# A change to a kernel

A Trainium2 kernel in raw Bass. Each change is traced through the code before it is run; then its result is given, and at the end why.

## The inputs

From the reference program:

~~~python
D_MODEL = 1024
BATCH = 1
SEQ = 1024
DEPTH = 2
N_A_LAYERS = DEPTH // 2
N_B_LAYERS = DEPTH - N_A_LAYERS
CONV_WIDTH = 31
N_HEADS = 8
HEAD_DIM = D_MODEL // N_HEADS // 2
V_DIM = 2 * HEAD_DIM
QK_WIDTH = N_HEADS * 2 * HEAD_DIM
V_WIDTH = N_HEADS * V_DIM
D_FF = -(-(8 * D_MODEL) // (3 * 256)) * 256
Q_BLOCK = 128
EPS = 1e-6
kernel_name = "yoco_conformer_diffattn_alibi"
_drawn_inputs = setup_inputs
def setup_inputs(seed: int = 0) -> dict:
    key = jax.random.key(seed)
    ks = iter(jax.random.split(key, 32))
    f32 = jnp.float32
    def nrm(shape, scale):
        return jax.random.normal(next(ks), shape, f32) * scale
    def gain(shape):
        return 1.0 + nrm(shape, 0.02)
    D = D_MODEL
    return {
        "x": nrm((BATCH, SEQ, D), 1.0),
        "conv_norm_g": gain((N_A_LAYERS, D)),
        "pw1_w": nrm((N_A_LAYERS, D, 2 * D), D ** -0.5),
        "pw1_b": nrm((N_A_LAYERS, 2 * D), 0.02),
        "dw_w": nrm((N_A_LAYERS, CONV_WIDTH, D), CONV_WIDTH ** -0.5),
        "dw_b": nrm((N_A_LAYERS, D), 0.02),
        "conv_ln_g": gain((N_A_LAYERS, D)),
        "conv_ln_b": nrm((N_A_LAYERS, D), 0.02),
        "pw2_w": nrm((N_A_LAYERS, D, D), D ** -0.5),
        "pw2_b": nrm((N_A_LAYERS, D), 0.02),
        "kv_norm_g": gain((D,)),
        "w_k": nrm((D, QK_WIDTH), D ** -0.5),
        "w_v": nrm((D, V_WIDTH), D ** -0.5),
        "attn_norm_g": gain((N_B_LAYERS, D)),
        "w_q": nrm((N_B_LAYERS, D, QK_WIDTH), D ** -0.5),
        "lambda_q1": nrm((N_B_LAYERS, HEAD_DIM), 0.1),
        "lambda_k1": nrm((N_B_LAYERS, HEAD_DIM), 0.1),
        "lambda_q2": nrm((N_B_LAYERS, HEAD_DIM), 0.1),
        "lambda_k2": nrm((N_B_LAYERS, HEAD_DIM), 0.1),
        "subln_g": gain((N_B_LAYERS, V_DIM)),
        "w_o": nrm((N_B_LAYERS, V_WIDTH, D), V_WIDTH ** -0.5),
        "ffn_norm_g": gain((DEPTH, D)),
        "ffn_w1": nrm((DEPTH, D, D_FF), D ** -0.5),
        "ffn_w3": nrm((DEPTH, D, D_FF), D ** -0.5),
        "ffn_w2": nrm((DEPTH, D_FF, D), D_FF ** -0.5),
        "final_norm_g": gain((D,)),
    }
def setup_inputs(seed=0):
    import zlib
    import numpy as np
    out = dict(_drawn_inputs(seed))
    spreads = {}
    factors = {'conv_norm_g': 3.462,
     'pw1_b': 2.898,
     'conv_ln_g': 2.968,
     'conv_ln_b': 3.198,
     'kv_norm_g': 4.477,
     'attn_norm_g': 6.401,
     'lambda_k2': 4.003,
     'subln_g': 6.205,
     'ffn_norm_g': 2.88,
     'final_norm_g': 2.812}
    for name, (base, spread) in spreads.items():
        noise = np.random.default_rng([zlib.crc32(name.encode()), seed]).standard_normal(out[name].shape)
        drawn = base * np.exp(spread * noise) if base else spread * noise
        out[name] = __import__('jax').numpy.asarray(drawn.astype(out[name].dtype))
    for name, factor in factors.items():
        out[name] = (out[name] * factor).astype(out[name].dtype)
    return out
~~~

## The kernel

This version passes the check below. Parts that the changes do not touch are left out, as marked.

~~~python
import math
from contextlib import ExitStack
from dataclasses import dataclass
import concourse.bass as bass
from concourse import mybir
F32 = mybir.dt.float32
F32R = mybir.dt.float32r
F16 = mybir.dt.float16
ALU = mybir.AluOpType
ACT = mybir.ActivationFunctionType
AX_X = mybir.AxisListType.X
P = 128
D = 1024
T = 1024
HT = 512
KC = D // P
TB = T // P
F = 2816
FC = F // P
CW = 31
# ... lines 21 to 29 left out
LA, LB = 0, 1
# ... lines 31 to 75 left out
AGAIN = PW2A + KC
# ... lines 77 to 89 left out
HC = KC // 2
# ... lines 91 to 98 left out
DOWN_BANKS = ((2, 3, 6, 7), (4, 5, 0, 1))
def each(*adds):
    return [(n, *add) for n in range(HC) for add in adds]
DOWN_ADDS = (each(("sum", (0, 0))), each(("product", (0, 0))),
# ... lines 103 to 107 left out
HIDDEN_SUM = {D_22: T_4, D_S3: T_3, D_S2: T_2, D_S1: T_1}
# ... lines 109 to 111 left out
DRING = 6
# ... lines 113 to 115 left out
def ring_load(d):
    p, k = divmod(d, PAIRS)
    return list(RINGED).index(p) * PAIRS + k
LOAD_STEPS = [d for d in range(STEPS_D) if d // PAIRS != D_S3]
LOAD_SEMS = 8
def loads_through(d):
    g = LOAD_STEPS.index(d)
    return sum(2 if e // PAIRS == D_S2 else 1 for e in LOAD_STEPS[g % LOAD_SEMS:g + 1:LOAD_SEMS])
# ... lines 124 to 126 left out
def weight_sums(d):
    p, k = divmod(d, PAIRS)
    return sum(n * PAIRS for q, n in SUMS_OF.items() if q < p) + SUMS_OF[p] * (k + 1)
def adds_through(p, n=None):
    before = sum(len(a) for a in DOWN_ADDS[:p])
    if n is None:
        return before + len(DOWN_ADDS[p])
    return before + max(i for i, (m, what, _) in enumerate(DOWN_ADDS[p]) if m == n and what == "product") + 1
def ubank(q):
    return UBANKS[q % len(UBANKS)]
def slot(b):
    return (b if b < AGAIN else b + 2) % RING
def slot_before(b):
    return b - {AGAIN: 2, AGAIN + 1: 2, AGAIN + 2: 6, AGAIN + 3: 6}.get(b, RING)
def uslot(q):
    return (q + 2 * slot(TAIL)) % USLOTS
def down_slot(d):
    return uslot(ALL_PRODUCTS + d)
def turn_bank(i):
    return (4, 0, 4, 0, 4, 0, 2, 6)[i]
Y_BLOCKS = (4, 5, 6, 7, 0, 1, 2, 3)
LATE = KC - 2
BEHIND = LATE - 1
def pair(n, hf):
# ... lines 151 to 164 stand in the diff
    if b < F0A.block0:
        return 4 * KC - 2 + b - PW2A + 1
    if b < PW2B:
        return F0A.result0 + b - F0A.block0 + 1
# ... lines 169 to 176 left out
def square(v, k, hf=0):
    return v * KC + k if v < SUM_F1 else v * KC + 2 * k + hf
def sums_through(v, j):
    return sum(SUM_MATMULS[:v]) + j + 1
def squares_added(v, k, hf=0):
    return ADDED_UP.index(v) * (KC - 1) + (k if v < SUM_F1 else 2 * k - 1 + hf)
# ... lines 183 to 187 left out
TAPS0 = 16
VEC_BEHIND = 3
LAST_X = 3 * P
CONV_OPS = CW + 1
# ... lines 192 to 199 left out
LAST = HEADS - 1
ORDER = [(0, 2, 1, 3, 4, 5)] + [(0, 1, 2, 3, 4, 5)] * (HEADS - 2) + [(0, 2, 4, 1, 3, 5)]
RESULTS = [(n, LA) for n in range(4)] + [(n, LB) for n in range(4)] + [(n, hf) for n in range(4, KC) for hf in (LA, LB)]
STORED = HEADS - 2
# ... lines 204 to 234 left out
    for part in range(4):
# ... lines 236 to 247 left out
    for k, hf in OPERAND_AT.get((h, i), ()):
# ... lines 249 to 257 left out
def plan():
    bank, before, idle, holder = {}, {}, [0, 1, 6], {0: None, 1: None, 6: None}
# ... lines 260 to 277 left out
KB = 1024
X_AT = 0
S_AT = 32 * KB
G_AT = S_AT + 64 * KB
RAW_AT = G_AT + 48 * KB
W_AT = RAW_AT + 8 * KB
RSTD_AT = W_AT + 32 * KB
# ... lines 285 to 287 left out
def trunk(nc, a, out):
    with ExitStack() as ctx:
# ... lines 290 to 296 left out
        Sh = at("Sh", [P, 2, KC, HT], F32R, S_AT)
        Sl = at("Sl", [P, 2, KC, HT], F32R, S_AT + 32 * KB)
# ... lines 299 to 308 left out
        cvA = at("cvA", [P, KC, HT], F32, G_AT + 17 * KB)
# ... lines 310 to 320 left out
        cg = at("cg", [P, HT], F32, G_AT + 37 * KB)
        tap = at("tap", [P, TAP_BUFS, HT], F32, G_AT + 39 * KB)
        cacc = at("cacc", [P, HT], F32, RSTD_AT + 2 * KB)
# ... lines 324 to 332 left out
        p1, q6, u4, va = (at(n, [P, HT], F32, R_AT + (8 + 2 * i) * KB)[:, :]
                          for i, n in enumerate(("p1", "q6", "u4", "va")))
# ... lines 335 to 338 left out
        g_dram = nc.dram_tensor("g_dram", (FC, 2, P, HT), F32, kind="Internal").ap()
        t_dram = nc.dram_tensor("t_dram", (4, PAIRS, P, HT), F32, kind="Internal").ap()
# ... lines 341 to 353 left out
        ob = at("ob", [P, HT], F32, G_AT + 44 * KB)
        ojunk = at("ojunk", [P, 4, P], F32, G_AT + 46 * KB)
        raw = [at(f"raw{r}", [P, KC, P], F32, RAW_AT + r * 4 * KB) for r in range(2)]
        usum = at("usum", [P, HC, HT], F32, R_AT + 8 * KB)
# ... lines 358 to 363 stand in the diff
        sc1 = at("sc1", [P, T], F32, R_AT + 14 * KB)
        qS = at("qS", [P, T], F32, W_AT + 16 * KB)
        kS = at("kS", [P, T], F32, W_AT + 20 * KB)
        oback = at("oback", [P, 2, KC, HT], F32, S_AT + 32 * KB)
# ... lines 368 to 387 left out
        ps = nc.alloc_psum_tensor("ps", [P, 8, HT], F32)
        def col(name, k=0):
            return vec[:, bass.ds(VECS[name][0] + k, 1)]
        def added_up(v):
            return cacc if v in (SUM_LN_A, SUM_LN_B) else mu
# ... lines 393 to 433 left out
        conv_s = sem("conv_s")
        p_ok = sem("p_ok")
        cg_s = sem("cg_s")
        cg_ok = sem("cg_ok")
        cv_ok = sem("cv_ok")
# ... lines 439 to 562 left out
        def _(sp):
# ... lines 564 to 566 left out
            for n, (name, (at0, rows)) in enumerate(VECS.items()):
                src = a[name]
# ... lines 569 to 655 left out
            def hidden_load(d):
# ... lines 657 to 665 left out
                if p in HIDDEN_SUM:
                    sp.wait_ge(t_out[HIDDEN_SUM[p]], 16 * (u // 2 + 1))
                    src = t_dram[HIDDEN_SUM[p], k]
                else:
# ... lines 670 to 674 left out
                    src = g_dram[c, hf]
# ... lines 676 to 683 left out
            def second_layer():
# ... lines 685 to 687 left out
                for i in range(len(blocks)):
                    if i + 4 < len(blocks):
                        _, what, c, b = blocks[i + 4]
# ... lines 691 to 786 left out
        def _(pool):
# ... lines 788 to 794 left out
            def att_passed(h, r):
                if h >= HEADS:
                    return
                b = att_block(h, r)
                pool.wait_ge(raw_in[b % 2], 16 * (b // 2 + 1))
# ... lines 800 to 814 stand in the diff
            pool.wait_ge(s_lo, OP_F0B * KC)
            bt = bias[:, :]
            pool.iota(sc1[:, :], pattern=[[1, T]], base=-(T - P), channel_multiplier=-1,
                      allow_small_or_imprecise_dtypes=True).then_inc(bias_ok, 1)
            pool.wait_ge(bias_ok, 1)
            pool.tensor_scalar(bt, sc1[:, :], Q_SHIFT / QK_SCALE, 0.0, ALU.mult, ALU.add).then_inc(bias_ok, 1)
            def head_bias(h):
# ... lines 822 to 824 left out
                pool.tensor_scalar(bt, bt, 0.5, 0.0, ALU.mult, ALU.add).then_inc(bias_ok, 1)
                pool.wait_ge(bias_ok, 2 * h + 3)
                pool.affine_select(out=bias[:, T - P:T], in_=bias[:, T - P:T], compare_op=ALU.is_ge, fill=MASKED,
# ... lines 828 to 840 left out
        def _(act):
            def squares(v, n, src, ready, value, hf=0):
# ... lines 843 to 845 left out
                if v in ADDED_UP:
                    dst = buf[:, (j - 1) % 2 if v < SUM_F1 else j % 2, :]
                    if n == 0:
                        dst = added_up(v)[:, :] if v < SUM_F1 else acc1[:, hf, :]
# ... lines 850 to 853 left out
                else:
                    dst = buf[:, j % 2, :]
                    if j >= 2:
                        act.wait_ge(sum_mm, sums_through(v, j - 2))
                act.activation(dst if len(src.shape) == 2 else by_block(dst), src, ACT.Square).then_inc(sq_ok, 1)
            def root(n, hf, v, j=0, bank=5):
                act.wait_ge(sum_mm, sums_through(v, j))
                act.activation(rstd[:, hf, :], ps[:, bank, :], ACT.Sqrt, bias=eps, scale=1.0 / D).then_inc(std_ok, 1)
            def hi(b):
# ... lines 863 to 874 left out
                act.activation(flat(ring_hi(b)), flat(raw[b % 2][:, 0:n, :]), ACT.Copy).then_inc(w_hi, 1)
            act.wait_ge(consts, 4)
            act.activation(spare, eps, ACT.Sqrt)
            for t in range(TB):
# ... lines 879 to 882 left out
                act.activation(xrs[:, t:t + 1], xss[:, t:t + 1], ACT.Sqrt, bias=eps, scale=1.0 / D).then_inc(xsd_ok, 1)
                if t == 3:
                    hi(0)
                    act.wait_ge(vec_ev, 3)
                    for k in range(KC):
                        act.wait_ge(xn_t, k + 1)
                        act.activation(Sh[:, LA, k, :], ps[:, k, :], ACT.Copy,
                                       scale=col("conv_norm_g", k)).then_inc(s_hi, 1)
                    hi(1)
            for k in range(KC):
                act.wait_ge(xn_t, KC + k + 1)
                act.activation(Sh[:, LB, k, :], ps[:, 4 + k % 4, :], ACT.Copy,
                               scale=col("conv_norm_g", k)).then_inc(s_hi, 1)
            def x_copies(q0):
                for q in range(q0, q0 + 4):
                    act.wait_ge(xr_t, q + 1)
                    act.activation(X(q % KC, q // KC), by_block(ps[:, 4 + q % 4, :]), ACT.Copy).then_inc(xr_ev, 1)
            def gate(n, hf):
                act.wait_ge(mm, 2 * pair(n, hf) + 1)
                q = pair(n, hf)
                if n:
                    act.wait_ge(u_ok, q - 1)
                act.activation(tmp[:, q % 2, :], ps[:, 2 * (q % 2), :], ACT.Sigmoid,
                               bias=col("pw1_b", KC + n)).then_inc(sig_ok, 1)
            def pad(n):
# ... lines 908 to 931 stand in the diff
            gate(0, LB)
            pad(0)
            hi(4)
# ... lines 935 to 940 left out
            x_copies(4)
            pad(1)
            hi(6)
# ... lines 944 to 983 stand in the diff
            def ln_square(hf, n):
                squares(SUM_LN_B if hf else SUM_LN_A, n, (cvB if hf else cvA)[:, n, :], xc_ok, KC * hf + n + 1)
            def ln_split(hf, n):
                c = (cvB if hf else cvA)[:, n, :]
                act.wait_ge(ln_t, KC * hf + n + 1)
                act.activation(c, c, ACT.Silu, bias=col("conv_ln_b", n), scale=col("conv_ln_g", n)).then_inc(ln_y, 1)
# ... lines 990 to 992 left out
                act.activation(Sh[:, LA, n, :], c, ACT.Copy).then_inc(s_hi, 1)
# ... lines 994 to 1007 left out
            hi(AGAIN + 1)
# ... lines 1009 to 1011 left out
            for n in range(KC):
                act.wait_ge(fx_ok, n + 1)
                act.activation(Sh[:, LA, n, :], tmp[:, n % 4, :], ACT.Copy, scale=col("ffn_norm_g", n)).then_inc(s_hi, 1)
# ... lines 1015 to 1018 left out
            act.activation(sq[:, 0, :], ps[:, 6, :], ACT.Sigmoid, bias=col("pw1_b", KC + BEHIND)).then_inc(sig_ok, 1)
            def ffn(f, beside):
                for i, (g, what, c, b) in enumerate(f.order()):
# ... lines 1022 to 1026 left out
                    for j, hf in enumerate(f.halves):
# ... lines 1028 to 1038 left out
                        elif what == "w3" and f is not F1:
                            act.wait_ge(g_ok, h + 1)
                            act.activation(G0h[:, c, :], tmp[:, 2 + c % 2, :], ACT.Copy).then_inc(hid_hi, 1)
# ... lines 1042 to 1053 left out
            for n in range(KC):
                hi(PW2B + n + 2)
                act.wait_ge(x_ok, KC + n + 1)
                act.activation(by_block(Sh[:, LB, n, :]), X(n, LB), ACT.Copy,
                               scale=col("ffn_norm_g", n)).then_inc(s_hi, 1)
                squares(SUM_F0B, n, X(n, LB), x_ok, KC + n + 1)
            root(3, LB, SUM_F0B)
            def att_high(hf, n, f):
                act.wait_ge(add_ok, f.last_added(n, 0) + 1)
                act.activation(by_block(Sh[:, hf, n, :]), X(n, hf), ACT.Copy).then_inc(s_hi, 1)
# ... lines 1064 to 1079 left out
            def att_split(h, r):
# ... lines 1081 to 1086 left out
                act.activation(flat(Wh[SLOT[r]]), flat(raw[b % 2]), ACT.Copy).then_inc(w_hi, 1)
            def wo_split(n):
# ... lines 1089 to 1099 left out
                act.activation(flat(Wh[n % 4][:, 0:size, :]), flat(raw[b % 2][:, 0:size, :]), ACT.Copy).then_inc(w_hi, 1)
# ... lines 1101 to 1151 left out
            def row(h, i):
                t, last = TB * h + i, h == LAST
# ... lines 1154 to 1220 left out
            for n in range(KC):
                for hf in F1.halves:
                    act.wait_ge(wo_ev, 2 * KC + 2 * n + hf + 1)
                    act.activation(by_block(Sh[:, hf, n, :]), X(n, hf), ACT.Copy,
                                   scale=col("ffn_norm_g", KC + n)).then_inc(s_hi, 1)
# ... lines 1226 to 1231 left out
            def sum_parts():
                for k in range(HC):
                    for to, hf in ((tv[1], LA), (tv[2], LB)):
                        act.activation(by_block(to[:, k, :]), X(k, hf), ACT.Copy,
                                       scale=col("ffn_norm_g", KC + k)).then_inc(t_e, 1)
# ... lines 1237 to 1240 left out
            def up_high(u, j):
# ... lines 1242 to 1251 left out
                src = {A11: raw[0][:, 0:HC, :], A12: raw[0][:, HC:KC, :], A22: raw[1][:, HC:KC, :],
# ... lines 1253 to 1285 left out
            def y_square(t):
# ... lines 1287 to 1291 left out
                act.activation(xrs[:, t:t + 1], yss[:, t:t + 1], ACT.Sqrt, bias=eps, scale=1.0 / D).then_inc(ysd_ok, 1)
            for d in range(STEPS_D):
# ... lines 1294 to 1304 left out
                act.activation(flat(Uh[down_slot(d)]), flat(down_weights(d)), ACT.Copy).then_inc(dw_hi, 1)
# ... lines 1306 to 1314 left out
                act.activation(Dh[d % GRING][:, :], hidden_chunk(d), ACT.Copy).then_inc(dg_hi, 1)
                if p == D_11 + 1 and 4 <= d % PAIRS < 4 + HC:
# ... lines 1317 to 1320 left out
                    act.activation(usum[:, n, :], ps[:, DOWN_BANKS[0][n], :], ACT.Copy).then_inc(p1_ok, 1)
# ... lines 1322 to 1324 left out
            def y_square_first(t):
# ... lines 1326 to 1330 left out
                act.activation(ybias[:, j:j + 1], yfirst[:, j:j + 1], ACT.Identity, bias=eps,
                               scale=1.0 / D).then_inc(yfirst_ok, 1)
            def y_square_last(t):
# ... lines 1334 to 1339 left out
                act.activation(xrs[:, t:t + 1], yss[:, t:t + 1], ACT.Sqrt, bias=ybias[:, j:j + 1],
                               scale=1.0 / D).then_inc(ysd_ok, 1)
# ... lines 1342 to 1350 left out
        def _(dve):
            def lo(b):
                if b >= BLOCKS:
                    return
                n = down_size(b)
                dve.wait_ge(w_hi, b + 1)
                dve.tensor_tensor(flat(ring_lo(b)), flat(raw[b % 2][:, 0:n, :]), flat(ring_hi(b)).bitcast(F32),
                                  ALU.subtract).then_inc(w_lo, 1)
            def add_square(v, n, hf=0):
# ... lines 1360 to 1363 left out
                dve.tensor_tensor(to, to, buf[:, j % 2, :], ALU.add).then_inc(acc_ok, 1)
            def recip(n, hf):
                dve.wait_ge(std_ok, n + 1)
                dve.reciprocal(rstd[:, hf, :], rstd[:, hf, :]).then_inc(rstd_ok, 1)
            def x_scaled(t):
# ... lines 1369 to 1373 left out
                dve.tensor_scalar(xn[:, t % 4, :], xrow[:, t, :], xrs[:, t:t + 1], None, ALU.mult).then_inc(xn_ok, 1)
            def x_low(hf, k):
                dve.wait_ge(s_hi, KC * hf + k + 1)
                dve.scalar_tensor_tensor(Sl[:, hf, k, :], ps[:, 4 + k % 4 if hf else k, :], col("conv_norm_g", k),
                                         Sh[:, hf, k, :].bitcast(F32), ALU.mult, ALU.subtract).then_inc(s_lo, 1)
# ... lines 1379 to 1385 left out
            lo(0)
            for k in range(KC):
                x_low(LA, k)
            lo(1)
# ... lines 1390 to 1393 left out
            def glu(n, hf):
                q = pair(n, hf)
                dve.wait_ge(mm, 2 * q + 2)
                dve.wait_ge(sig_ok, q + 1)
# ... lines 1398 to 1429 stand in the diff
            dve.tensor_tensor(lpair[:, :, :], lamv[:, 0:4:2, :], lamv[:, 1:4:2, :], ALU.mult).then_inc(lam_s, 1)
            dve.wait_ge(lam_s, 1)
            dve.tensor_reduce(lsum, lpair[:, :, :], AX_X, ALU.add).then_inc(lam_s, 1)
# ... lines 1433 to 1450 stand in the diff
                        dve.wait_ge(lam_s, 4)
                        dve.tensor_scalar(neg_lam, neg_lam, -LAMBDA_INIT, None, ALU.add).then_inc(lam_s, 1)
                    if (n, i) in LOW_AT:
# ... lines 1454 to 1460 stand in the diff
            def ln_scale(hf, n):
                c = (cvB if hf else cvA)[:, n, :]
                dve.wait_ge(xc_ok, KC * hf + n + 1)
                dve.tensor_tensor(c, c, rstd[:, hf, :], ALU.mult).then_inc(ln_t, 1)
            def ln_low(hf, n):
                dve.wait_ge(s_hi, ((OP_LN_B if hf else OP_LN_A)) * KC + n + 1)
# ... lines 1467 to 1474 stand in the diff
                    add_square(SUM_LN_A, n - 1)
            add_square(SUM_LN_A, KC - 1)
            glu(KC - 1, LB)
            recip(0, LA)
# ... lines 1479 to 1481 left out
            for n in range(KC):
                ln_low(LA, n)
                if n in (4, 6):
                    lo(PW2A + n // 2 - 2)
            def pw2_out(hf, n):
                r = (F0A.result0 - 2 if hf == LA else F0B.result0) - KC + n
                dve.wait_ge(mm, r + 1)
                dve.scalar_tensor_tensor(X(n, hf), by_block(ps[:, n % 4, :]), col("pw2_b", n), X(n, hf),
                                         ALU.add, ALU.add).then_inc(x_ok, 1)
            for n in range(KC):
                if n < KC - 2:
                    lo(PW2A + n + 2)
# ... lines 1494 to 1496 left out
                if n == KC - 2:
                    lo(AGAIN)
            add_square(SUM_F0A, KC - 1)
            lo(AGAIN + 1)
            lo(F0A.block0)
            recip(1, LA)
            dve.wait_ge(rstd_ok, 2)
            for n in range(KC + 2):
                if n < KC:
                    if n >= 4:
                        dve.wait_ge(s_lo, OP_F0A * KC + n - 3)
                    dve.tensor_tensor(by_block(tmp[:, n % 4, :]), X(n, LA), by_block(rstd[:, LA, :]),
                                      ALU.mult).then_inc(fx_ok, 1)
                if n >= 2:
                    m = n - 2
                    dve.wait_ge(s_hi, OP_F0A * KC + m + 1)
                    dve.scalar_tensor_tensor(Sl[:, LA, m, :], tmp[:, m % 4, :], col("ffn_norm_g", m),
                                             Sh[:, LA, m, :].bitcast(F32), ALU.mult, ALU.subtract).then_inc(s_lo, 1)
                if n == 5:
                    lo(F0A.block0 + 1)
            def glu_behind():
                dve.wait_ge(mm, F0A.result0)
                dve.wait_ge(sig_ok, pair(BEHIND, LB) + 1)
                dve.scalar_tensor_tensor(upB[:, BEHIND, PAD:UP], ps[:, 7, :], col("pw1_b", BEHIND), sq[:, 0, :],
                                         ALU.add, ALU.mult).then_inc(u_ok, 1)
            def ffn(f, beside):
# ... lines 1523 to 1528 left out
                for i, (g, what, c, b) in enumerate(f.order()):
# ... lines 1530 to 1538 left out
                    for j, hf in enumerate(f.halves):
# ... lines 1540 to 1544 left out
                        if what == "w1" and not f.scaled:
                            dve.wait_ge(mm, f.result0 + r + 1)
                            if f is F1 and c:
                                dve.wait_ge(g_ok, h - 1)
                            dve.tensor_tensor(plain, ps[:, bank, :], rstd[:, hf, :], ALU.mult).then_inc(t1_ok, 1)
                        elif what == "w3" and f.scaled:
                            dve.wait_ge(mm, f.result0 + r + 1)
                            dve.wait_ge(silu_ok, h + 1)
                            dve.tensor_tensor(gated, ps[:, bank, :], plain, ALU.mult).then_inc(g_ok, 1)
                            left = g, c
                        elif what == "w3":
                            t = f.plain(g, c, j)
                            dve.wait_ge(mm, f.result0 + r + 1)
                            if f is F1 and c:
                                dve.wait_ge(g_st[hf], 16 * c)
                            dve.tensor_tensor(gated, ps[:, bank, :], rstd[:, hf, :], ALU.mult).then_inc(t3_ok, 1)
                            dve.wait_ge(t3_ok, t + 1)
                            dve.wait_ge(silu_ok, h + 1)
                            dve.tensor_tensor(gated, gated, plain, ALU.mult).then_inc(g_ok, 1)
                            if f is not F1:
                                left = g, c
                        elif what == "w2":
                            dve.wait_ge(mm, f.result0 + r + 1)
                            dve.tensor_tensor(X(c, hf), by_block(ps[:, bank, :]), X(c, hf), ALU.add).then_inc(add_ok, 1)
            def beside_f0a(i):
                if i == 0:
                    glu_behind()
                for s in range(STEPS * i, min(STEPS * (i + 1), KC * CONV_OPS)):
# ... lines 1573 to 1579 stand in the diff
                if SUM_AT <= i < SUM_AT + 4:
                    for n in range(max(2 * (i - SUM_AT), 1), 2 * (i - SUM_AT) + 2):
                        add_square(SUM_LN_B, n)
                if i == ROOT_AT:
# ... lines 1584 to 1592 left out
            def operand_low(op, hf, n, gain=None):
                dve.wait_ge(s_hi, op + 1)
                dve.scalar_tensor_tensor(by_block(Sl[:, hf, n, :]), X(n, hf), 1.0 if gain is None else gain,
                                         by_block(Sh[:, hf, n, :].bitcast(F32)), ALU.mult, ALU.subtract).then_inc(s_lo, 1)
            for n in range(KC):
                lo(PW2B + n + 2)
                pw2_out(LB, n)
                if n:
                    operand_low(OP_F0B * KC + n - 1, LB, n - 1, col("ffn_norm_g", n - 1))
# ... lines 1602 to 1604 left out
            operand_low(OP_F0B * KC + KC - 1, LB, KC - 1, col("ffn_norm_g", KC - 1))
# ... lines 1606 to 1631 left out
            def projected(h, m):
# ... lines 1633 to 1636 left out
                if m < 2:
                    dve.scalar_tensor_tensor(qS[:, cs], ps[:, BANK["p", h, m], :], Q_SHIFT, rstd[:, m % 2, :],
                                             ALU.mult, ALU.mult).then_inc(pj_ev, 1)
                else:
                    dve.tensor_tensor((kS, vS)[m // 2 - 1][:, cs], ps[:, BANK["p", h, m], :], rstd[:, m % 2, :],
                                      ALU.mult).then_inc(pj_ev, 1)
            def qk_low(h, hf):
                cs = slice(hf * HT, (hf + 1) * HT)
                for n, (lo, hi, st) in enumerate(((Ql, Qh, qS), (Kl, Kh, kS))):
                    dve.wait_ge(qk_hi, 4 * h + 2 * hf + n + 1)
                    dve.tensor_tensor(lo[:, cs], st[:, cs], hi[:, cs].bitcast(F32), ALU.subtract).then_inc(qk_lo, 1)
            def score_rows(t, c):
# ... lines 1649 to 1655 left out
                dve.tensor_tensor_reduce(sc1[:, 0:w] if c else sc0[:, t % 2, 0:w],
                                         flat(ps[:, 2 + 2 * c:4 + 2 * c, :])[:, 0:w], bias[:, b0:b0 + w],
                                         -QK_SCALE / Q_SHIFT, 3e38, ALU.add, ALU.min, negmax[:, m:m + 1]).then_inc(s_ev, 1)
            def att_weights(t):
# ... lines 1660 to 1666 left out
                dve.tensor_scalar(rlam, rowsum[:, m:m + 1], rr[:, 1:2], neg_lam, ALU.mult, ALU.mult).then_inc(att_s, 1)
                dve.wait_ge(att_s, 2 * t + 2)
                dve.scalar_tensor_tensor(p0, sc1[:, 0:w], rlam, p0, ALU.mult, ALU.add).then_inc(a_ok, 1)
# ... lines 1670 to 1683 left out
            def out_norm(h, i0, i1, turn):
# ... lines 1685 to 1688 left out
                dve.tensor_tensor(oss(h, i0, i1), oss(h, i0, i1), first_shares(h, i0, i1),
                                  ALU.mult).then_inc(orec_ok, 1)
                dve.wait_ge(orec_ok, 2 * turn + 2)
                dve.tensor_tensor(o, o, oss(h, i0, i1).unsqueeze(2).to_broadcast([P, i1 - i0, P]),
                                  ALU.mult).then_inc(o_ev, 1)
            def operand_low_part(k, hf):
                dve.wait_ge(o_hi, OPERAND_TURN[k, hf] + 1)
                dve.scalar_tensor_tensor(Sl[:, hf, k, :], ps[:, BANK["b", k, hf], :], sub_g,
                                         Sh[:, hf, k, :].bitcast(F32), ALU.mult, ALU.subtract).then_inc(o_lo, 1)
# ... lines 1698 to 1711 left out
            def row(h, i):
                t, last = TB * h + i, h == LAST
# ... lines 1714 to 1814 left out
            def up_low(u, j):
                q = PRODUCTS * u + j
                r = uslot(q)
                src = {A11: raw[0][:, 0:HC, :], A12: raw[0][:, HC:KC, :], A22: raw[1][:, HC:KC, :],
# ... lines 1819 to 1899 left out
            def down_sums(d):
# ... lines 1901 to 1905 left out
                w, one, two = draw[n % DRING][:, :, :], dkeep[0][k][:, :, :], dkeep[1][k][:, :, :]
# ... lines 1907 to 1961 left out
            def down_adds(p, i0, i1):
                done = adds_through(p - 1) if p else 0
                for i in range(i0, min(i1, len(DOWN_ADDS[p]))):
                    n, what, to = DOWN_ADDS[p][i]
# ... lines 1966 to 1969 left out
                    if done + i >= HC:
                        dve.wait_ge(dx_ok, done + i - HC + 1)
                    src = ps[:, DOWN_BANKS[p % 2][n], :] if what == "product" else usum[:, n, :]
                    if to == "sum":
                        dve.tensor_tensor(usum[:, n, :], src, usum[:, n, :], ALU.add).then_inc(dx_ok, 1)
                    else:
                        x = X(HC * to[0] + n, to[1])
                        dve.tensor_tensor(x, by_block(src), x, ALU.add).then_inc(dx_ok, 1)
            def y_row(t):
# ... lines 1979 to 1982 left out
                dve.scalar_tensor_tensor(yout[t][:, :], flat(ps[:, b0:b0 + 2, :]), xrs[:, t:t + 1],
                                         grow[:, :], ALU.mult, ALU.mult).then_inc(y_ok, 1)
# ... lines 1985 to 2004 left out
        def _(pe):
# ... lines 2006 to 2025 left out
            def dense(b, bank, src_h, src_l, chunks, free, value, ready=None):
                s = slot(b)
                pe.wait_ge(w_lo, b + 1)
                pe.wait_ge(free, value)
                for k in range(chunks):
                    if ready is not None:
                        ready(k)
                    ins = product(ps[:, bank, :], Wh[s][:, k, :], Wl[s][:, k, :], src_h[:, k, :], src_l[:, k, :],
                                  k == 0, k == chunks - 1)
                ins.then_inc(mm, 1)
# ... lines 2036 to 2042 left out
            def pw1_results(n, hf):
                ready = s_ready(hf * KC) if n == 0 else None
                for what in range(2):
                    if n == 0:
                        free, value = s_lo, KC * hf + 1 + what
                    else:
                        free, value = (u_ok if what else sig_ok), pair(n, hf) - 1
                    dense(gate_block(n) + what, 2 * (pair(n, hf) % 2) + what, Sh[:, hf], Sl[:, hf], KC, free, value, ready)
                    ready = None
                    yield what
            def x_raw(q0):
                for q in range(q0, q0 + 4):
                    hf, k = q // KC, q % KC
                    if q < 4:
                        pe.wait_ge(s_lo, 2 * KC)
                    else:
                        pe.wait_ge(xr_ev, q - 3)
                    for t in range(4):
# ... lines 2061 to 2070 stand in the diff
                          stop=n == KC - 1).then_inc(mean_mm, 1)
            def sum_up(v, hf=0, bank=5):
                pe.wait_ge(acc_ok, squares_added(v, KC - 1, hf))
                if v:
# ... lines 2075 to 2090 left out
            for n in range(1, LATE):
                for hf in (LA, LB):
                    if (n, hf) != (BEHIND, LB):
                        pw1_pair(n, hf)
                    if n < 3:
# ... lines 2096 to 2105 stand in the diff
            for n in range(KC):
                free, value = (u_ok, pair(LATE if n // 2 else KC - 1, LB) + 1) if n < 4 else (x_ok, n - 3)
                dense(PW2A + n, n % 4, Sh[:, LA], Sl[:, LA], KC, free, value, s_ready(OP_LN_A * KC) if n == 0 else None)
            def sum_beside(k):
# ... lines 2110 to 2116 stand in the diff
                    return first(r)
                r -= ring
                for g, what, c, b in f.order():
                    j = r - (b - f.block0) * f.nh
                    if 0 <= j < f.nh:
                        if what == "w1":
                            return (silu_ok, f.hidden(g, c, j) + 1) if f.scaled else (t1_ok, f.plain(g, c, j) + 1)
                        if what == "w3":
                            return (g_ok, f.hidden(g, c, j) + 1) if f.scaled else (t3_ok, f.plain(g, c, j) + 1)
                        return add_ok, f.added(g, c, j) + 1
            def both(f, op, first, i, g, what, c, b):
# ... lines 2128 to 2133 left out
                for k in range(chunks):
                    for m in range(3):
                        for j in f.halves:
                            if m == 0 and i == 0:
                                pe.wait_ge(s_lo, op * KC + f.nh * k + j + 1)
                            h, l = Sh[:, j, k, :], Sl[:, j, k, :]
# ... lines 2140 to 2143 left out
            def ffn(f, op, first, beside):
                for i, (g, what, c, b) in enumerate(f.order()):
# ... lines 2146 to 2256 left out
            def operand_turn(k, hf):
# ... lines 2258 to 2263 left out
                for j in range(4):
                    src = oback[:, hf, k, j * P:(j + 1) * P] if k < STORED else orow[:, 4 * hf + j, :]
# ... lines 2266 to 2455 left out
~~~

## The check

Each version is built for the chip and then run in the instruction-level simulator with its race detector on. The run must end, and the outputs must be finite and agree with the reference within bounds. A version can fail by a data race, a semaphore race, a deadlock, NaN or inf, wrong values, a read of memory that it has not written, or a refusal by the build. The simulator fills memory that was never written with NaN and refuses most reads of bytes that still belong to an earlier tile.

## Change 1, to the kernel above

~~~diff
--- before.py
+++ after.py
@@ -151,14 +151,22 @@
     return PAIRS1.index((n, hf))
 PAIRS1 = [(n, hf) for n in range(BEHIND) for hf in (LA, LB)] + [(n, LA) for n in range(BEHIND, KC)] + \
     [(n, LB) for n in range(LATE, KC)] + [(BEHIND, LB)]
-CONV_V, CONV_G = (0, 1, 3, 5, 7), (2, 4, 6)
-IN_BANKS = CONV_V[2:]
-LOW_AT = {(0, 16): 4, (0, 24): 5, (1, 16): 6, (1, 24): 7, (3, 16): 10, (3, 21): 11, (5, 2): 14, (5, 7): 15}
-GLU_AT = {(0, 8): (0, LB), (0, 28): (1, LA), (1, 8): (1, LB), (1, 20): (2, LA), (3, 14): (3, LB), (3, 30): (4, LA),
-          (5, 13): (6, LA), (5, 28): (7, LA), (7, 13): (6, LB)}
+SHARE = (0, 0, 17, 11, 13, 11, 12, 11)
+SHARED = tuple(n for n in range(KC) if SHARE[n])
 TAP_BUFS = 4
-def tap_slot(m, i):
-    return (m * (CW - 2) + i - 2) % TAP_BUFS
+LOW_AT = {(0, 16): 4, (0, 24): 5, (1, 16): 6, (1, 24): 7, (3, 15): 10, (3, 18): 11, (4, 16): 12, (4, 18): 13,
+          (5, 2): 14, (5, 5): 15}
+GLU_AT = {(0, 8): (0, LB), (0, 28): (1, LA), (1, 8): (1, LB), (1, 20): (2, LA), (2, 13): (3, LA), (3, 12): (3, LB),
+          (4, 13): (4, LB), (5, 11): (6, LA), (6, 6): (7, LA), (7, 4): (6, LB)}
+JOIN_AT = {(3, 4): 2, (6, 3): 5, (7, 3): 6}
+def shared_before(n):
+    return sum(SHARE[:n])
+def tap_slot(n, i):
+    return (shared_before(n) - 2 * SHARED.index(n) + i - 2) % TAP_BUFS
+def on_vector(hf, n):
+    return CW if hf else CW - SHARE[n]
+def vector_before(hf, n):
+    return sum(on_vector(0, m) + (1 if SHARE[m] else 0) for m in range(KC if hf else n)) + (CW * n if hf else 0)
 def results_through(b):
     if b < PW2A:
         return 2 * pair(b // 2, LA if b // 2 == BEHIND else LB) + b % 2 + 1
@@ -358,6 +366,7 @@
         Wh = [at(f"Wh{r}", [P, KC, P], F32R, W_AT + r * 8 * KB) for r in range(RING)]
         Wl = [at(f"Wl{r}", [P, KC, P], F32R, W_AT + r * 8 * KB + 4 * KB) for r in range(RING)]
         rstd = at("rstd", [P, 2, HT], F32, RSTD_AT)
+        parts = (rstd[:, 0, :], cacc[:, :])
         vS = at("vS", [P, T], F32, R_AT)
         bias = at("bias", [P, T], F16, R_AT + 4 * KB)
         sc0 = at("sc0", [P, 2, T], F32, R_AT + 6 * KB)
@@ -800,15 +809,16 @@
                 at0 = VECS["attn_norm_g" if r == Q_R else "kv_norm_g"][0]
                 g = vec[:, at0:at0 + KC].unsqueeze(2).to_broadcast([P, KC, P])
                 pool.tensor_tensor(raw[b % 2][:, :, :], raw[b % 2][:, :, :], g, ALU.mult).then_inc(raw_ok, 1)
-            for m, n in enumerate(CONV_G):
+            for m, n in enumerate(SHARED):
                 o = cvA[:, n, :]
-                for i in range(2, CW):
+                done = shared_before(n) - 2 * m
+                for i in range(2, SHARE[n]):
                     dst = cg[:, :] if i % 2 else o
-                    pool.wait_ge(p_ok, m * CW + i + 1)
+                    pool.wait_ge(p_ok, shared_before(n) + i + 1)
                     if i >= 4:
-                        pool.wait_ge(cg_s, m * (CW - 2) + i - 3)
-                    pool.tensor_tensor(dst, dst, tap[:, tap_slot(m, i), :], ALU.add).then_inc(cg_s, 1)
-                pool.wait_ge(cg_s, (m + 1) * (CW - 2))
+                        pool.wait_ge(cg_s, done + i - 3)
+                    pool.tensor_tensor(dst, dst, tap[:, tap_slot(n, i), :], ALU.add).then_inc(cg_s, 1)
+                pool.wait_ge(cg_s, done + SHARE[n] - 2)
                 pool.tensor_tensor(o, o, cg[:, :], ALU.add).then_inc(cg_ok, 1)
             att_passed(0, Q_R)
             att_passed(0, K_R)
@@ -908,24 +918,21 @@
                 act.wait_ge(u_ok, pair(n, LA) + 1)
                 act.activation(upB[:, n, 0:PAD], upA[:, n, HT:UP], ACT.Copy).then_inc(pad_ok, 1)
             def taps(n, i0, i1):
-                m = CONV_G.index(n)
+                m = SHARED.index(n)
                 for i in range(i0, i1):
-                    j = i // 2 + (TAPS0 if i % 2 else 0)
+                    j = CW - SHARE[n] + i
                     wj = dw[:, j * KC + n:j * KC + n + 1]
                     src = upA[:, n, j:j + HT]
                     if i == 0:
                         act.wait_ge(u_ok, pair(n, LA) + 1)
                         act.wait_ge(zero_ok, 1)
-                        act.activation(cvA[:, n, :], src, ACT.Identity, bias=col("dw_b", n), scale=wj).then_inc(p_ok, 1)
-                    elif i == 1:
-                        if m:
-                            act.wait_ge(cg_ok, m)
-                        act.activation(cg[:, :], src, ACT.Copy, scale=wj).then_inc(p_ok, 1)
-                    else:
-                        k = m * (CW - 2) + i - 2
-                        if k >= TAP_BUFS:
-                            act.wait_ge(cg_s, k - TAP_BUFS + 1)
-                        act.activation(tap[:, tap_slot(m, i), :], src, ACT.Copy, scale=wj).then_inc(p_ok, 1)
+                    if i == 1 and m:
+                        act.wait_ge(cg_ok, m)
+                    k = shared_before(n) - 2 * m + i - 2
+                    if i >= 2 and k >= TAP_BUFS:
+                        act.wait_ge(cg_s, k - TAP_BUFS + 1)
+                    dst = tap[:, tap_slot(n, i), :] if i >= 2 else (cg[:, :] if i else cvA[:, n, :])
+                    act.activation(dst, src, ACT.Copy, scale=wj).then_inc(p_ok, 1)
             hi(2)
             gate(0, LA)
             hi(3)
@@ -944,40 +951,42 @@
             gate(2, LA)
             x_copies(8)
             hi(7)
-            taps(2, 0, 10)
+            taps(2, 0, 8)
             gate(2, LB)
             x_copies(12)
             pad(2)
             hi(8)
             hi(9)
-            taps(2, 10, 19)
+            taps(2, 8, SHARE[2])
             gate(3, LA)
-            taps(2, 19, CW)
+            taps(3, 0, 6)
             gate(3, LB)
             pad(3)
             hi(10)
             hi(11)
+            taps(3, 6, SHARE[3])
             gate(4, LA)
             pad(4)
-            taps(4, 0, 9)
+            taps(4, 0, 7)
             gate(4, LB)
             hi(12)
             hi(13)
-            taps(4, 9, 18)
+            taps(4, 7, SHARE[4])
             gate(5, LA)
             hi(14)
             hi(15)
             pad(5)
-            taps(4, 18, 27)
+            taps(5, 0, 7)
             gate(6, LA)
             pad(6)
-            taps(4, 27, CW)
-            taps(6, 0, 6)
+            taps(5, 7, SHARE[5])
+            taps(6, 0, 4)
             gate(7, LA)
             pad(7)
-            taps(6, 6, 15)
+            taps(6, 4, SHARE[6])
+            taps(7, 0, 3)
             gate(6, LB)
-            taps(6, 15, CW)
+            taps(7, 3, SHARE[7])
             def mean(hf):
                 act.wait_ge(mean_mm, KC * (hf + 1))
                 act.activation(mu[:, :], ps[:, 4, :], ACT.Copy, scale=1.0 / D).then_inc(mu_ok, 1)
@@ -1398,32 +1407,43 @@
                 dve.scalar_tensor_tensor((upB if hf else upA)[:, n, PAD:UP], ps[:, 2 * (q % 2) + 1, :], col("pw1_b", n),
                                          tmp[:, q % 2, :], ALU.add, ALU.mult).then_inc(u_ok, 1)
             def conv(hf, n, i):
-                m = n if hf else CONV_V.index(n)
                 up, o = (upB, cvB[:, n, :]) if hf else (upA, cvA[:, n, :])
-                two = (ps[:, 6, :], ps[:, 7, :]) if hf == LA and n in IN_BANKS else (o, cacc[:, :])
-                before = (len(CONV_V) * hf + m) * CW
-                if i == CW:
-                    dve.wait_ge(conv_s, before + CW)
-                    dve.tensor_tensor(o, o, two[1], ALU.add).then_inc(cv_ok, 1)
+                w, before = on_vector(hf, n), vector_before(hf, n)
+                shared = not hf and SHARE[n]
+                part = parts[n % 2]
+                two = (ps[:, 6, :], ps[:, 7, :]) if shared else (o, cacc[:, :])
+                if i == w:
+                    dve.wait_ge(conv_s, before + w)
+                    if shared:
+                        dve.tensor_tensor(part, part, ps[:, 7, :], ALU.add).then_inc(conv_s, 1)
+                    else:
+                        dve.tensor_tensor(o, o, cacc[:, :], ALU.add).then_inc(cv_ok, 1)
                     return
                 dst = two[i % 2]
-                j = i // 2 + (TAPS0 if i % 2 else 0)
+                j = i // 2 + (-(-w // 2) if i % 2 else 0)
                 wj = dw[:, j * KC + n:j * KC + n + 1]
                 src = up[:, n, j:j + HT]
                 if i == 0:
                     dve.wait_ge(u_ok, 2 * KC if hf else pair(n, LA) + 1)
                     dve.wait_ge(pad_ok if hf else zero_ok, n + 1 if hf else 1)
-                if i < 2 and (hf or m):
-                    dve.wait_ge(cv_ok, len(CONV_V) * hf + m)
-                if i == 0:
-                    if two[0] is not o:
+                    if shared:
                         dve.wait_ge(xr_ev, 2 * KC)
+                    dve.wait_ge(conv_s, before)
                     dve.tensor_scalar(dst, src, wj, col("dw_b", n), ALU.mult, ALU.add).then_inc(conv_s, 1)
                 elif i == 1:
+                    if hf or n == 1:
+                        dve.wait_ge(cv_ok, KC * hf + n)
                     dve.tensor_scalar(dst, src, wj, None, ALU.mult).then_inc(conv_s, 1)
                 else:
                     dve.wait_ge(conv_s, before + i - 1)
-                    dve.scalar_tensor_tensor(o if i == CW - 1 else dst, src, wj, dst, ALU.mult, ALU.add).then_inc(conv_s, 1)
+                    last = shared and i == (w - 1) // 2 * 2
+                    if last and n >= 4:
+                        dve.wait_ge(cv_ok, n - 1)
+                    dve.scalar_tensor_tensor(part if last else dst, src, wj, dst, ALU.mult, ALU.add).then_inc(conv_s, 1)
+            def join(n):
+                dve.wait_ge(conv_s, vector_before(LA, n + 1))
+                dve.wait_ge(cg_ok, SHARED.index(n) + 1)
+                dve.tensor_tensor(cvA[:, n, :], cvA[:, n, :], parts[n % 2], ALU.add).then_inc(cv_ok, 1)
             lo(2)
             lo(3)
             dve.wait_ge(lam_in, 16 * 4)
@@ -1433,18 +1453,18 @@
             dve.wait_ge(vec_ev, 3)
             dve.tensor_scalar(sub_g, col("subln_g"), 1.0 - LAMBDA_INIT, None, ALU.mult).then_inc(lam_s, 1)
             glu(0, LA)
-            for n in CONV_V:
-                if n == 3:
+            for n in range(KC):
+                if n == 2:
                     glu(2, LB)
                     lo(8)
                     lo(9)
-                    glu(3, LA)
+                if n == 4:
+                    join(3)
+                    glu(4, LA)
                 if n == 5:
-                    glu(4, LB)
-                    lo(12)
-                    lo(13)
+                    join(4)
                     glu(5, LA)
-                for i in range(CONV_OPS):
+                for i in range(on_vector(LA, n) + 1):
                     if (n, i) == (1, 0):
                         dve.wait_ge(lam_e, 1)
                         dve.tensor_tensor(neg_lam, lexp[:, 1:2], lexp[:, 0:1], ALU.subtract).then_inc(lam_s, 1)
@@ -1454,7 +1474,10 @@
                         lo(LOW_AT[n, i])
                     if (n, i) in GLU_AT:
                         glu(*GLU_AT[n, i])
+                    if (n, i) in JOIN_AT:
+                        join(JOIN_AT[n, i])
                     conv(LA, n, i)
+            join(KC - 1)
             def centre(hf, n):
                 c = (cvB if hf else cvA)[:, n, :]
                 dve.tensor_tensor(c, c, mu[:, :], ALU.subtract).then_inc(xc_ok, 1)
@@ -1467,8 +1490,7 @@
                 dve.tensor_tensor(Sl[:, LA, n, :], (cvB if hf else cvA)[:, n, :], Sh[:, LA, n, :].bitcast(F32),
                                   ALU.subtract).then_inc(s_lo, 1)
             dve.wait_ge(mu_ok, 1)
-            dve.wait_ge(cv_ok, len(CONV_V))
-            dve.wait_ge(cg_ok, len(CONV_G))
+            dve.wait_ge(cv_ok, KC)
             for n in range(KC):
                 centre(LA, n)
                 if n >= 2:
@@ -1573,7 +1595,7 @@
                     conv(LB, *divmod(s, CONV_OPS))
                 if i == CENTRE_AT:
                     dve.wait_ge(mu_ok, 2)
-                    dve.wait_ge(cv_ok, len(CONV_V) + KC)
+                    dve.wait_ge(cv_ok, 2 * KC)
                 if CENTRE_AT <= i < CENTRE_AT + 4:
                     for n in range(2 * (i - CENTRE_AT), 2 * (i - CENTRE_AT) + 2):
                         centre(LB, n)
@@ -2061,10 +2083,7 @@
                         ins = transpose(ps[:, 4 + q % 4, t * P:(t + 1) * P], xrow[:, 4 * hf + t, k * P:(k + 1) * P])
                     ins.then_inc(xr_t, 1)
             def mean(hf, n):
-                if hf == LA and n in CONV_G:
-                    pe.wait_ge(cg_ok, CONV_G.index(n) + 1)
-                else:
-                    pe.wait_ge(cv_ok, len(CONV_V) + n + 1 if hf else CONV_V.index(n) + 1)
+                pe.wait_ge(cv_ok, KC * hf + n + 1)
                 if n == 0 and hf == LA:
                     pe.wait_ge(xr_ev, 2 * KC)
                 pe.matmul(ps[:, 4, :], ones[:, :], (cvB if hf else cvA)[:, n, :], start=n == 0,
@@ -2096,10 +2115,10 @@
                         x_raw(8 * (n - 1) + 4 * hf)
             for n in range(LATE, KC):
                 pw1_pair(n, LA)
-            for n in range(4):
+            for n in range(5):
                 mean(LA, n)
             pw1_pair(LATE, LB)
-            for n in range(4, KC):
+            for n in range(5, KC):
                 mean(LA, n)
             pw1_pair(KC - 1, LB)
             sum_up(SUM_LN_A)
@@ -2110,7 +2129,7 @@
                 if k == 4:
                     sum_up(SUM_F0A)
             for what in range(2):
-                dense(AGAIN + what, 6 + what, Sh[:, LB], Sl[:, LB], KC, cv_ok, len(CONV_V), None if what else sum_beside)
+                dense(AGAIN + what, 6 + what, Sh[:, LB], Sl[:, LB], KC, cv_ok, KC, None if what else sum_beside)
             def freed(f, r, first):
                 ring = 6 if f.nh == 2 else 4
                 if r < ring:
~~~

### Trace

1. Hunks, in order.
- Constants: `CONV_V/CONV_G/IN_BANKS` go; `SHARE = (0,0,17,11,13,11,12,11)`, `JOIN_AT`, and new `LOW_AT/GLU_AT`, `tap_slot`, `vector_before` come.
- `parts = (rstd[:, 0, :], cacc[:, :])`, two 2 KB accumulators.
- Pool: sums taps 2..SHARE-1 for n=2..7; `p_ok`, `cg_s`, `cg_ok`.
- ACT `taps`: the last SHARE taps, no bias; new call order.
- DVE `conv`: first taps, banks 6/7 for n≥2, `conv_s`, `cv_ok`; new `join`.
- DVE loop: all n, with joins.
- Waits on `cv_ok` rebased in centre, LB centre, PE `mean`, and the AGAIN dense. Mean split is 5/3.

2. Tap cover. For n=2, `on_vector` = 14: even i 0..12 gives j 0..6, odd i gives j = 7..13; ACT uses `j = CW - SHARE[n] + i` = 14..30. For n=6, w=19: ceil is 10, so evens give j 0..9 and odds 10..18; ACT gives 19..30. For LB, w=31 gives offset 16, the old `TAPS0`. The bias moved from ACT's `Identity` to DVE's i=0 `col("dw_b", n)`, once per n. Each tap is counted once.

3. `conv_s` counts. Unshared n adds 31; shared adds w taps plus the part add. `vector_before(0,n)` = 0, 31, 62, 77, 98, 117, 138, 158, and 179 after n=7; LB is 179+31n. The `i == w` branch increments `conv_s` when shared and `cv_ok` otherwise, which matches. LB's range of `CONV_OPS` = 32 steps reaches i=31=w.

4. Pool and ACT counts. `p_ok` bases `shared_before` are 0, 17, 28, 41, 52, 64. Tap number k for n=3, i=2 is 17-2+0 = 15, slot 3, and n=2 ended at k=14. ACT waits `cg_s >= k-3`; Pool counts SHARE-2 per block, 15 after n=2, so `done` = 15 for n=3. Last: n=7, i=10, k = 64-10+8 = 62, and Pool's total is 75-12 = 63. ACT's `cg` write at i=1 waits `cg_ok >= m`. Pool's final `o + cg` waits for the full `cg_s`. Slots and counts agree.

5. Does any bank 6/7 access race? n=2, i=0 waits `xr_ev >= 16`, after ACT's reads of banks 4 to 7. For n≥3, i=0 waits `conv_s >= before`, including the previous part add that read bank 7. DVE ops there have one PSUM input and fp32 output. PE uses banks 0 to 3 for pw1 and 4 for `mean`; AGAIN on 6/7 waits `cv_ok >= 8`, whose last join itself waited for the last part add. No collision is visible.

6. Part buffers. `cacc` sits at `RSTD_AT + 2 * KB`, so it is the second rstd row; `parts[0]` is the first row, disjoint. The last even tap (i=12, 18, 16, 18, 18, 18) writes part, reading bank 6. n=4 waits `cv_ok >= 3`: increments run n=0, n=1, join(2), so 3 means join(2) has read rstd row 0. n=5 waits 4 (join(3)), n=6 waits 5, n=7 waits 6 (join(5) at (6,3)). Good.

7. But n=3 has no such wait, since `n >= 4`. Is its write of `cacc` at i=18 ordered after n=1's final add, which reads `cacc` and increments only `cv_ok` (2)? The i=18 op waits `conv_s >= 77+17` = 94. The instructions supplying counts 63 to 94 come after that add on the same queue. The Trainium skill's PSUM page states that VectorE's queue is strict FIFO, and its VectorE page says the next op does not start until the pipe empties, with the unsafe case measured being read-after-write. A completed later DVE op thus stands behind a finished earlier read, about thirty ops back. The kernel also relies on prefix completion elsewhere (`ins.then_inc(mm, 1)` on the last matmul only), though that is PE. This is the thinnest ordering found; whether the detector credits it on DVE is not printed.

8. Do later users of rstd row 0 and `cacc` follow the joins? DVE waits `cv_ok >= 8` before `centre`; ACT's first square into `cacc` waits `xc_ok`; `root` waits on `sum_mm`, downstream of those squares. Both lie after join(7). LB's i=1 waits `cv_ok >= 8+n` before reusing `cacc`. Ordered. Whether an unseen buffer overlaps rstd row 0 earlier is left out.

9. GLU and lo order. DVE's glu sequence is (0,LA),(0,LB),(1,LA),(1,LB),(2,LA),(2,LB),(3,LA),(3,LB),(4,LA),(4,LB),(5,LA),(6,LA),(7,LA),(6,LB),(7,LB): PAIRS1 order. lo runs 4..7, 8, 9, 10..15. Keys lie inside their ranges: (2,13) in 0..14, (4,18) in 0..18.

10. Deadlock, first stretch. DVE at n=2 runs glu(2,LB), needing `gate(2, LB)`, which follows `taps(2,0,8)`; those need only Pool and `u_ok >= 5` from (1,20). lo(8) and lo(9) need hi(8), hi(9), after `x_copies(12)`; PE's x_raw(12) needs `xr_ev` 12, from `x_copies(8)`. Then (2,13) glu(3,LA) needs `gate(3, LA)`, behind `taps(2,8,17)`. Join(2) at (3,4) needs `cg_ok` 1, those same taps. It moves.

11. Middle. ACT's taps(3,0,6) needs `u_ok` 7, already there. glu(3,LB) at (3,12) needs gate(3,LB), next on ACT. hi(10)/hi(11) need mm 15/16, then lo(10), lo(11). join(3) needs taps(3,6,11), before gate(4,LA); pad(4) needs glu(4,LA), right after join(3). lo(12), lo(13) at (4,16), (4,18) follow hi(12), hi(13), which need mm 19, 20. PE's (6,LA) needs `w_lo >= 14`: supplied.

12. Last. pad(5) needs glu(5,LA) after join(4), whose taps(4) precede gate(5,LA). join(5) at (6,3) needs taps(5), before gate(7,LA); taps(6,0,4) needs `u_ok` 12, from (5,11). PE's `mean` 0..4 needs `cv_ok` 5, join(4), so pw1(6,LB) follows and glu(6,LB) at (7,4) finds mm 28. Taps(7,3,11) follow gate(6,LB), then join(7), then the last of means 5..7. ACT's `mean(0)` then gives `mu_ok`. No cycle.

13. PE `mean` waits `KC * hf + n + 1`, right because `cv_ok` rises in n order, joins included. LB centre at 2*KC = 16 is the full count. `wait_ge(conv_s, 0)` at n=0 is trivially met. Removed names could survive in omitted lines; that is not visible.

14. Weighing: counts, coverage, banks and cross-engine waits all close. The riskiest new access is n=3's write to `cacc` after n=1's read, closed by the in-order DVE queue together with `dve.wait_ge(conv_s, before + i - 1)`. If that were not credited, the first failure would be a data race. The forecast is a pass.

Verdict before the run: it passes the check (chance of passing: 76 in 100).

### Result

The version passed the check. It also gave the right result on a Trainium2 chip.

## Why change 1 passed

A near version deadlocked:

~~~text
DeadlockException: Deadlock detected!
simulate(): machine quiescent with 42 timeline(s) still parked — deadlock:
  core 0 I-11028: parked on SemWait { wait: SyncWait { sync_type: semaphore, id: 136, ant_name: Some("u_ok"), wait_mode: sem_ge_imm, wait_value: Some(7), wait_reg: None }, receive_overhead_ns: 29 }
  core 0 I-11045: pa
~~~

From that version to this one:

~~~diff
--- before.py
+++ after.py
@@ -168,16 +168,4 @@
 def vector_before(hf, n):
     return sum(on_vector(0, m) + (1 if SHARE[m] else 0) for m in range(KC if hf else n)) + (CW * n if hf else 0)
-def pair(n, hf):
-    return PAIRS1.index((n, hf))
-PAIRS1 = [(n, hf) for n in range(BEHIND) for hf in (LA, LB)] + [(n, LA) for n in range(BEHIND, KC)] + \
-    [(n, LB) for n in range(LATE, KC)] + [(BEHIND, LB)]
-CONV_V, CONV_G = (0, 1, 3, 5, 7), (2, 4, 6)
-IN_BANKS = CONV_V[2:]
-LOW_AT = {(0, 16): 4, (0, 24): 5, (1, 16): 6, (1, 24): 7, (3, 16): 10, (3, 21): 11, (5, 2): 14, (5, 7): 15}
-GLU_AT = {(0, 8): (0, LB), (0, 28): (1, LA), (1, 8): (1, LB), (1, 20): (2, LA), (3, 14): (3, LB), (3, 30): (4, LA),
-          (5, 13): (6, LA), (5, 28): (7, LA), (7, 13): (6, LB)}
-TAP_BUFS = 4
-def tap_slot(m, i):
-    return (m * (CW - 2) + i - 2) % TAP_BUFS
 def results_through(b):
     if b < PW2A:
~~~

The easiest break is the GLU schedule. The change drops `glu(3, LA)` from the loop head, so only `(2, 13): (3, LA)` in the new `GLU_AT` issues it. `pair(3, LA)` is 6; DVE's `conv(LA, 3, 0)`, ACT's `taps(3, 0, 6)` and `pad(3)` all wait for `u_ok` at 7. Step (2, 13) lies in n=2's range 0..14, and `gate(3, LA)` stands on ACT before those waits, so the seventh increment arrives.

The near version restates the old tables after the new ones, and Python keeps the last binding. The old `GLU_AT` has no `(3, LA)` entry, so DVE's increments stop at six before block 3. The message's `u_ok` with `wait_value: Some(7)` is that missing increment; which instruction I-11028 is, the message does not say: DVE, ACT and PE all have a wait at that value, PE's being the second `dense` of `pw1_results(4, LA)`, whose `pair(n, hf) - 1` is 7. The rule comes from the code: a wait that only its own engine's increments can meet needs them issued earlier on that engine, and `GLU_AT` is read only by key.

The old `tap_slot(m, i)` returned too. Called with n, it sends n=3's first tap to slot 3, last filled with k=13, but ACT's wait at i=1 for `cg_ok` 1 stands behind Pool's wait for the full `cg_s` of n=2, so that tap has been read. That tap is not reached; the deadlock comes first.

The trace in hindsight. The forecast was right. Steps 9 and 10 decided it: `GLU_AT` in `PAIRS1` order, with (2, 13) inside 0..14; step 4 recounts the tap slots correctly.

Step 11 is false in "needs `u_ok` 7, already there": when ACT reaches `taps(3, 0, 6)` it has only just issued `gate(3, LA)`, on which the seventh increment depends; that wait is real, and its value is the one in the near version's message.

Step 7 quotes "the next op does not start until the pipe empties" without the page's qualifier, "A next op that is not held starts earlier". Its `cacc` doubt is settled by the pass for the checker; the correct chip run only shows no harm seen.

Step 11's mm 15/16 and 19, 20 rested on `hi` lines left out.

To carry over. When a schedule table keyed by loop position replaces explicit calls, list every entry that the waits need, check each key falls inside the new loop range, and check that no later definition of the same name overrides the table.
